# A change to a kernel

A Trainium2 kernel in raw Bass. Each change is traced through the code before it is run; then its result is given, and at the end why.

## The inputs

From the reference program:

~~~python
D_MODEL = 1024
BATCH = 1
SEQ = 512
DEPTH = 2
CTX_LEN = 256
GRID_W = 64
D_MIX = D_MODEL
D_CONV = D_MIX // 2
CONV_WIDTH = 31
H_MLSTM = 4
D_MLSTM = D_MIX - D_CONV
HD_MLSTM = D_MLSTM // H_MLSTM
MLSTM_CHUNK = 64
N_GATES = 4
EVEN_IN = 2 * D_CONV + 4 * D_MLSTM + N_GATES * H_MLSTM
D_POOL = D_MIX // 4
POOL_WINDOWS = (2, 4, 8, 16)
POOL_GROUP = D_POOL // len(POOL_WINDOWS)
HEAD_DIM = 128
N_Q_HEADS = (D_MIX - D_POOL) // HEAD_DIM
N_KV_HEADS = 2
Q_PER_KV = N_Q_HEADS // N_KV_HEADS
D_Q = N_Q_HEADS * HEAD_DIM
D_KV = N_KV_HEADS * HEAD_DIM
ODD_IN = D_POOL + D_Q + 2 * D_KV
Q_BLOCK = 128
ROPE_THETA = 10000.0
D_FF = 256 * ((8 * D_MODEL // 3 + 255) // 256)
FFN_CONV_WIDTH = 3
N_EVEN = (DEPTH + 1) // 2
N_ODD = DEPTH // 2
EPS = 1e-6
ADA_STD = 0.5
kernel_name = 'hybrid_conv_mlstm_pool_gqa_dit_block'
~~~

The reference program's inputs, by name, type and shape:

~~~text
x: float32 [1, 512, 1024]
c: float32 [1, 1024]
ctx: float32 [1, 256, 1024]
c_ctx: float32 [1024]
ada_w: float32 [2, 1024, 6144]
ada_b: float32 [2, 6144]
mix_pre_g: float32 [2, 1024]
mix_post_g: float32 [2, 1024]
ffn_pre_g: float32 [2, 1024]
ffn_post_g: float32 [2, 1024]
ffn_w_in: float32 [2, 1024, 5632]
ffn_conv_w: float32 [2, 3, 2816]
ffn_w_out: float32 [2, 2816, 1024]
even_w_in: float32 [1, 1024, 3088]
even_w_out: float32 [1, 1024, 1024]
conv_dw_w: float32 [1, 31, 512]
conv_ln_g: float32 [1, 512]
conv_ln_b: float32 [1, 512]
mlstm_gate_b: float32 [1, 4, 4]
mlstm_norm_g: float32 [1, 512]
odd_w_in: float32 [1, 1024, 1536]
odd_w_out: float32 [1, 1024, 1024]
pool_w: float32 [1, 4, 64, 64]
pool_scale: float32 [1, 256]
q_norm_g: float32 [1, 128]
k_norm_g: float32 [1, 128]
~~~

## The kernel

This version passes the check below. Parts that the changes do not touch are left out, as marked.

~~~python
from collections import namedtuple
from contextlib import ExitStack
import numpy as np
import concourse.bass as bass
from concourse import mybir
F32 = mybir.dt.float32
F32R = mybir.dt.float32r
ALU = mybir.AluOpType
ACT = mybir.ActivationFunctionType
AX = mybir.AxisListType
P = 128
D = 1024
KD = D // P
LAT = 512
CTX = 256
T = LAT + CTX
NT = T // P
NL = LAT // P
# ... lines 19 to 27 left out
N_Q, N_KV = 6, 2
WINDOWS = (2, 4, 8, 16)
FFN_GROUPS = (8, 8, 6)
SEGS = {T: ((0, LAT), (LAT, T)), LAT: ((0, LAT),)}
# ... lines 32 to 41 left out
class Steps:
    def __init__(self, eng, sem):
        self.eng, self.sem, self.count, self.reg, self.per, self.first = eng, sem, 0, None, 0, 0
# ... lines 45 to 52 left out
    def loop(self, reg, per):
        self.reg, self.per, self.first = reg, per, self.count
    def end(self, trips):
        assert self.count - self.first == self.per, (self.count - self.first, self.per)
        self.count = self.first + self.per * trips
# ... lines 58 to 60 left out
def plan():
    order = [("cond", 1, 0), ("vec", 1, 0), ("xt", 1, 0), ("ada", 1, 0), ("conv", 4, 2), ("gate", 1, 2), ("qkov", 7, 2),
             ("turned", 2, 0), ("o", 1, 2), ("mlstm", 2, 0), ("out0", 1, KD)]
    for l in range(2):
        if l:
            order += [("in1", 4, 2), ("kin", 1, 2), ("vin", 1, 2), ("att", 2, 0), ("out1", 1, KD)]
        for g, size in enumerate(FFN_GROUPS):
# ... lines 68 to 97 left out
SEGMENTS = (((0, 0, 1, None), (0, 1, 3, FIRST), (1, 0, 1, SECOND), (1, 1, 3, THIRD), (2, 0, 1, FOURTH), (2, 1, 2, None)),
            ((0, 0, 1, None), (0, 1, FFN_GROUPS[0] // 2 - 1, None))
            + tuple((g, 0, size // 2, None) for g, size in enumerate(FFN_GROUPS) if g))
# ... lines 101 to 104 left out
def mlstm_steps():
    steps, e = [], 0
    for s in ORDER:
# ... lines 108 to 111 left out
        steps.append([(e + n, x) for n, x in enumerate(of_tile)])
# ... lines 113 to 119 left out
ITEMS = [("S", 0, q) for q in range(6)]
ITEMS += [("X", h - 1, 0) if q == "X" else ("S", h, q) for h in range(1, HEADS) for q in (0, 1, 2, 3, 4, 5, "X")]
PAIRS = {"out0": (2, 0, 1, 3), "out1": (1, 2, 0, 3)}
def build(nc, a, out):
    U, G, N_GRANULES = plan()
    TOK = token_stages()
    ctx = ExitStack()
    with ctx:
        used = {}
        def sem(name):
            if name not in used:
                used[name] = ctx.enter_context(nc.semaphore(name))
            return used[name]
# ... lines 133 to 135 left out
        def place(name, shape, dt=F32, offset=None):
            size = int(np.prod(shape[1:])) * (2 if dt == mybir.dt.bfloat16 else 4)
            if offset is None:
                offset = at[0]
                at[0] += (size + 31) // 32 * 32
                assert at[0] <= top, (name, at[0] - top)
            assert offset + size <= top, name
            return nc.alloc_sbuf_tensor_at(name, shape, dt, offset=offset)
# ... lines 144 to 171 left out
        A0 = at[0]
# ... lines 173 to 203 left out
        hid = place("hid", [P, 8, T], offset=A0 + 24576)
        xn = [place(f"xn{b}", [P, D], offset=SCR + 4096 * b) for b in range(2)]
        tb = [place(f"tb{b}", [P, KD, P], offset=A0 + 18432 + 24576 * b) for b in range(2)]
        junk = place("junk", [P, 512], offset=A0 + 22528)
        junk_x = place("junk_x", [P, D], mybir.dt.bfloat16, offset=A0 + 47104)
        junk_0 = place("junk_0", [P, D], offset=H0)
        gates = [place("gates00", [P, 2, D], offset=A0), place("gates01", [P, 2, D], offset=ADA),
                 place("gates10", [P, 1, D], offset=ADA + 1024), place("gates11", [P, 1, D], offset=ADA + 5120)]
        ada_0 = place("ada_0", [P, 6, KD, 2 * P], offset=A0)
        ada_p1 = place("ada_p1", [P, 2, 2, 256], offset=W_EDGE)
        h_32 = [place(f"h_32{k}", [P, T], offset=H0 + (KD + k) * T * 4) for k in range(KD)]
        xT = place("xT", [P, KD, T], offset=A0 + 49152)
        vrows = place("vrows", [P, 6, P], offset=W_LO + 3 * 4096)
        ada_c = place("ada_c", [P, 4, 512], offset=A0 + 36864)
        ada_acc = place("ada_acc", [P, 512], offset=SCR + 6176)
        ada_d = place("ada_d", [P, 512], offset=SCR + 8224)
        ada_r = place("ada_r", [P, 512], offset=SCR + 8192)
        sums_last = [place("sums_last0", [P, 512], offset=(U0 + 3 * U_LEN * 4 + 31) // 32 * 32),
                     place("sums_last1", [P, 512], offset=W_EDGE + 1024 + (U_LEN * 4 + 31) // 32 * 32)]
        sums_even = [[ada_c[:, 2 * q + e, :] for e in range(2)] for q in range(2)]
        ada_e = place("ada_e", [P, 2, 512], offset=W_EDGE)
        sums_of = [ada_acc[:, :], ada_d[:, :]]
        sums_beside = {"out0": [[ada_s[:, e, x_, :] for x_ in range(2)] for e in range(2)], "down00": [sums_of, [ada_e[:, x_, :] for x_ in range(2)]]}
        inb = place("inb", [P, 8, LAT], offset=A0)
# ... lines 228 to 234 stand in the diff
        rotw = place("rotw", [P, P], offset=A0 + 32768)
        icnt = place("icnt", [P, 2, LAT], offset=A0 + 34304)
        poolw = place("poolw", [P, 2, P], offset=A0 + 38400)
        PW = LAT + 16
        pu = place("pu", [P, 2, PW], offset=A0 + 39424)
        ps2 = place("ps2", [P, 2, PW], offset=A0 + 43648)
        ps4 = place("ps4", [P, 2, PW], offset=A0 + 47872)
        asq = place("asq", [P, 2, T], offset=A0 + 52096)
        adiag = place("adiag", [P, 2, T], offset=A0 + 58240)
        swapped = place("swapped", [P, 2, 2, LAT], offset=A0 + 74624)
        rot_gain = small[:, 8:10]
        rt1 = place("rt1", [P, 2, LAT], offset=A0 + 64384)
        ptile = place("ptile", [P, 2, T], offset=A0 + 68480)
        pT = place("pT", [P, 2, T], offset=A0 + 74624)
        acol = place("acol", [P, 36], offset=ADA)
        arow = place("arow", [P, 24, 4], offset=ADA + 256)
        acc = ctx.enter_context(nc.psum_tensor("acc", [P, 2, 2, 2 * 512], F32))
        m_dram = nc.dram_tensor("m_rows", (2, HEADS, T), F32, kind="Internal").ap()
        g_dram = nc.dram_tensor("g_rows", (6, D), F32, kind="Internal").ap()
        ada0_in = [sem(f"ada0_in{q}") for q in range(8)]
        ada0_sums, ada0_rows, ada0_cols = sem("ada0_sums"), sem("ada0_rows"), sem("ada0_cols")
        x_in = [sem(f"x_in{j}") for j in range(NT)]
        ada1_sums, ada1_cols, mods0 = sem("ada1_sums"), sem("ada1_cols"), sem("mods0")
        raw_full = [sem("raw_full0"), sem("raw_full1")]
# ... lines 259 to 271 left out
        def psum_free(eng, u, i=0):
            eng.wait_ge(set_free[u % 2], u // 2 + 1 + i)
# ... lines 274 to 344 left out
        def load_vectors(eng, first, end):
            for q in range(first, end):
# ... lines 347 to 356 left out
        def load_token(sp, name, w, first, k):
# ... lines 358 to 360 left out
            sp.dma_start(raw[:, n % 2].rearrange("p (k a) c -> p k (a c)", k=2),
                         w[:, first + 2 * pair_of(name, g):first + 2 * pair_of(name, g) + 2, 512 * a:512 * a + 512]
# ... lines 363 to 369 left out
        def _(sp):
            sp.dma_start(ident[:, :], a["identity"]).then_inc(sem("ident_in"), 16)
            for s, name in enumerate(("c", "c_ctx")):
# ... lines 373 to 378 left out
            def load_ada_0(first, end):
                for pos in range(first, end):
# ... lines 381 to 398 left out
            for part in range(2):
                n = G["gate"] + part
                sp.wait_ge(low, n + 3)
                for q, (dst, src) in enumerate(((0, 4), (4, 12), (32, 0), (36, 8))):
# ... lines 403 to 434 left out
            def load_beside(name, w, first, order):
                seq, l, cols = BESIDE[name]
                for what, k in order:
                    if what == "k":
                        load_token(sp, name, w, first, k)
# ... lines 440 to 450 left out
            for l in range(2):
                if l:
# ... lines 453 to 466 left out
                    load_unit(sp, G["vin"], w, 1280)
# ... lines 468 to 480 left out
                for g, off, count, chunks in SEGMENTS[l]:
                    first, name, w = firsts[g], f"down{l}{g}", w_ffn_out[l]
                    if chunks:
# ... lines 484 to 492 left out
                        for j, c in enumerate(chunks):
                            load_ada(sp, c.seq, 1, c.per_cols * i + c.cols, i, c.per_seq)
                            if last:
                                for k in (2 * j, 2 * j + 1):
                                    load_token(sp, name, w, first, k)
                            else:
                                load_up(g, off + count, j)
                    elif ahead:
# ... lines 501 to 518 left out
                    if name in BESIDE:
                        load_beside(name, w, first, (("c", 0), ("k", 4), ("k", 5), ("c", 1), ("k", 6), ("k", 7)))
                    else:
                        for k in range(begun, FFN_GROUPS[g]):
                            load_token(sp, name, w, first, k)
# ... lines 524 to 561 left out
        def product(pe, u, n, rhs, ready, segs=SEGS[T], i=0, ada=None, of=None, halves=(0, 1), amid=None, apart=True):
            s = u % 2
            psum_free(pe, u, i)
            passes = [(seg,) for seg in reversed(segs)] if apart else [segs]
            for e, spans in enumerate(passes):
                for part in range(2):
# ... lines 568 to 570 left out
                    for kk in range(4):
# ... lines 572 to 574 left out
                        for m in halves:
                            c = slice(m * P, (m + 1) * P)
                            for q, (w, x_) in enumerate(((w_hi, rhs[0]), (w_hi, rhs[1]), (w_lo, rhs[0]))):
# ... lines 578 to 585 left out
        def first_products(pe, u, n, rhs, segs, ready, between):
            for e, (t0, t1) in enumerate(segs):
                for x in range(2):
                    s = (u + x) % 2
                    if not e:
                        psum_free(pe, u + x)
                    for part in range(2):
# ... lines 593 to 597 left out
                        for kk in range(4):
                            k = 4 * part + kk
                            for m in range(2):
                                c = slice(m * P, (m + 1) * P)
                                for q, (w, x_) in enumerate(((0, rhs[0]), (0, rhs[1]), (1, rhs[0]))):
# ... lines 603 to 616 left out
        def token_step(pe, name, lhs, a, g, j):
            half, m_ = TOK[name].half, G[name] + a * TOK[name].half + g
            for kk in range(2):
                k = 2 * pair_of(name, g) + kk
                for q, (w, x_) in enumerate(((w_hi, lhs[0]), (w_lo, lhs[0]), (w_hi, lhs[1]))):
# ... lines 622 to 627 left out
        def last_tile(pe, name, lhs, j):
            half = TOK[name].half
            for c in range(2):
                if c:
                    pe.wait_ge(tile_free, TOK[name].tiles + 3)
                for g in range(half):
                    m_ = G[name] + half + g
                    for kk in range(2):
                        k = 2 * pair_of(name, g) + kk
                        for q, (w, x_) in enumerate(((w_hi, lhs[0]), (w_lo, lhs[0]), (w_hi, lhs[1]))):
# ... lines 638 to 641 left out
        def token_products(pe, name, lhs, ready, freed=None, amid=None, begun=False):
            t, d, n = TOK[name], U[name], G[name]
            nt, half = t.nt, t.half
            if not freed and not begun:
                psum_free(pe, d)
            for a in range(2):
                if a and t.edge:
                    for j in range(nt):
# ... lines 650 to 652 left out
                        elif j >= 2:
# ... lines 654 to 696 left out
        def _(pe):
            def always(k):
                pass
            def transpose(dst, src, rows_=P):
                return nc.tensor.transpose(dst, src, ident[0:rows_, 0:rows_])
# ... lines 702 to 708 left out
            psum_free(pe, U["cond"])
# ... lines 710 to 712 left out
            psum_free(pe, u)
            psum_free(pe, U["vec"])
            def turn_vectors():
                pe.wait_ge(sem("vec_in"), 16 * N_VECTORS)
                for b, (n, col) in enumerate(((92, 0), (84, 92), (66, 176), (66, 242), (124, 308))):
# ... lines 718 to 739 left out
            def ada_1_cols():
                pe.wait_ge(ada1_sums, 1)
                psum_free(pe, v)
# ... lines 743 to 779 left out
            psum_free(pe, u)
            pe.wait_ge(sem("rows_ready"), 1)
            for x_, row in enumerate((5, 0, 3, 4)):
# ... lines 783 to 786 left out
            for j in range(NT):
                if j == 3:
                    u += 1
                    psum_free(pe, u)
# ... lines 791 to 793 left out
            def conv_mean():
                psum_free(pe, U["mlstm"])
                pe.wait_ge(sem("conv_done"), 1)
                for t in range(4):
                    for (t0, t1), c in zip(SEGS[T], (HALF, U_CTX)):
# ... lines 799 to 823 left out
            for z, (kind, hd, q) in enumerate(ITEMS):
# ... lines 825 to 827 left out
                if z >= 2:
                    was, of, q_ = ITEMS[z - 2]
                    if was == "S":
                        pe.wait_ge(sem("p_ready"), 16 * of + STEPS[q_][-1][0] + 1)
                    else:
                        pe.wait_ge(sem("merged_ready"), of + 1)
                elif not z:
# ... lines 835 to 837 left out
                if kind == "S":
                    for t0, t1 in (SEGS[T] if ORDER[q] >= NL else SEGS[LAT]):
# ... lines 840 to 853 left out
                if not z:
                    pe.wait_ge(sem("ln_sq_summed"), 1)
                    for t0, t1 in SEGS[T]:
                        last = nc.tensor.matmul(acc[:, 1, 1, t0:t1], ones[:, :], ln_sq[0][:, t0:t1], start=True, stop=True)
                    last.then_inc(sem("ln_var"), 1)
                    psum_free(pe, U["mlstm"] + 1)
# ... lines 860 to 873 left out
            def ffn(l, edge, tokens):
                segs, nt = SEGS[tokens], tokens // P
# ... lines 876 to 906 left out
            def keys_turned(m):
                pe.wait_ge(sem("asq_ready"), N_Q + m + 1)
                for j in range(NT):
                    to = bank(own, m, 1)[:, j * P:(j + 1) * P] if j < 4 else bank(other, 1, 1)[:, (2 * m + j - 4) * P:(2 * m + j - 3) * P]
                    last = transpose(to, asq[:, m, j * P:(j + 1) * P])
                last.then_inc(sem("asq_used"), 1)
            def heads_01():
                q = TOK["down02"].chain + NT
                pe.wait_ge(t_ready, KD + q)
                pe.wait_ge(t_other, q)
                pe.wait_ge(sem("rotw_in"), 16)
                nc.tensor.matmul(bank(own, 0, 1)[:, 0:2], rotw[:, :], vec1[:, 82:84], start=True, stop=True)
                squares_turned(0, other)
            def heads_23():
                pe.wait_ge(sem("gain_taken"), 1)
                squares_turned(1, own)
            def heads_45():
                psum_free(pe, U["vin"])
                pe.wait_ge(sem("sums_taken"), 1)
                squares_turned(2, other)
            product(pe, U["in1"] + 2, G["in1"] + 4, h, always, segs=SEGS[LAT], amid=heads_01)
            product(pe, U["in1"] + 3, G["in1"] + 6, h, always, segs=SEGS[LAT], amid=heads_23)
            tile_wait("down02", 2)
            pe.wait_ge(sem("sums_taken"), 2)
            product(pe, U["kin"], G["kin"], h, always, amid=heads_45)
            def scores(n):
# ... lines 933 to 946 stand in the diff
            pe.wait_ge(low, n + 6)
            pe.wait_ge(sem("sums_taken"), 3)
            for j in range(NT):
                c = slice((j % 4) * 256, (j % 4) * 256 + 256)
                for k in range(KD):
                    slot = (n + k // 4) % 4
                    for q, (w, x) in enumerate(((w_hi, h_hi), (w_hi, h_lo), (w_lo, h_hi))):
                        last = nc.tensor.matmul(acc[:, u % 2, j // 4, c], x[:, k, j * P:(j + 1) * P], w[:, slot, k % 4, :],
                                                start=(k == 0 and q == 0), stop=(k == KD - 1 and q == 2))
                if j == 3:
                    last.then_inc(sem("v_tiles"), 1)
                if j == NT - 1:
                    last.then_inc(unit_done, 1)
                if j == 0:
                    psum_free(pe, U["att"])
                    pe.wait_ge(sem("pooled"), 1)
                    for m in range(2):
                        last = nc.tensor.matmul(bank(own, m, 0), poolw[:, m, :], pu[:, m, 8:8 + LAT], start=True, stop=True)
                    last.then_inc(sem("pool_full"), 1)
                    keys_turned(0)
                if j == 1:
# ... lines 968 to 984 stand in the diff
                if hd >= 2 and i == 0:
                    pe.wait_ge(h_ready, HEADS + hd - 1)
                c = (hd % 2) * 512 + i * P
                for j in range(NT):
                    last = nc.tensor.matmul(acc[:, 1, 1, c:c + P], v1[:, j, (hd // 3) * HD:(hd // 3 + 1) * HD],
                                            pT[:, n % 2, j * P:(j + 1) * P], start=(j == 0), stop=(j == NT - 1))
# ... lines 991 to 1005 stand in the diff
                    for j in (n % 2, n % 2 + 2):
# ... lines 1007 to 1013 stand in the diff
            token_products(pe, "out1", h, lambda k: pe.wait_ge(h_ready, HEADS + k - 1) if k >= 2 else pe.wait_ge(sem("pool_low"), 1),
                           begun=True)
            ffn(1, "out1", LAT)
        @block.scalar
        def _(act):
            sa = Steps(act, sem("act_step"))
            mods_flat = mods[:, :, :, :, :].rearrange("p l c k s -> p l (c k) s")
            def take_high(n, i=0):
                if n >= N_GRANULES:
                    return
                act.wait_ge(raw_full[n % 2], loaded(n, i))
                dst = w_of(n)[0]
                nc.scalar.activation(dst, raw[:, n % 2], ACT.Copy).then_inc(high, 1)
            def unit_high(n, i=0):
                take_high(n, i)
                take_high(n + 1, i)
            def take_ada(l, u, c, i=0):
                bias = (vec0, vec1)[l]
                nv = len(c.vectors)
                for q in range(4):
                    t = 4 * c.cols + q + 4 * c.per_cols * i
                    at_ = 1008 + nv * q
                    dst = mods_flat[:, l, bass.ds(t, 1), :] if nv == 2 else mods_flat[:, l, bass.ds(t, 1), c.vectors[0]]
                    src = acc[:, u % 2, 0, at_:at_ + nv]
# ... lines 1038 to 1073 left out
            def token_part(name, a):
                t, n = TOK[name], G[name]
                for g in range(t.half):
                    granule_used(act, name, a * t.half + g)
                    take_high(n + a * t.half + g + 4)
            def edge(name, l, comp):
# ... lines 1080 to 1082 left out
                for g in range(name == "out0", half - 1):
                    granule_used(act, name, g)
                    take_high(n + g + 4)
# ... lines 1086 to 1088 left out
                take_high(n + half + 3)
                if on:
                    take_high(n + half + 4)
                nc.scalar.activation(mark[:, 5:6], eps[:, 0:1], ACT.Sqrt)
                act.wait_ge(y_eps, EDGES.index(name) + 1)
                for j in range(nt):
                    if j == nt - 1 and name == "down02":
                        for g in range(1, half):
                            granule_used(act, name, half + g)
                            take_high(n + half + g + 4)
                    q = t.chain + j
                    if not on and j == nt - 1:
                        for c, to in enumerate((ysq[:, j, 1:2], xsq[:, NT - 1:NT])):
                            act.wait_ge(sem("quarter_summed"), c + 1)
                            k = slice(512 + 256 * c, 768 + 256 * c)
# ... lines 1104 to 1114 left out
                    if j == nt - 1 and name != "down02":
                        for g in range(1, half - 1):
                            granule_used(act, name, half + g)
                            take_high(n + half + g + 4)
# ... lines 1119 to 1122 left out
                        take_high(n + 2 * half + 3)
# ... lines 1124 to 1165 left out
            def first_high(p):
                act.wait_ge(mods0, p + 1)
                for k in (2 * p, 2 * p + 1):
                    for s_, (t0, t1) in enumerate(SEGS[T]):
# ... lines 1170 to 1184 left out
            take_high(0)
            ada_0_rows(3)
            take_high(1)
# ... lines 1188 to 1190 left out
            unit_high(2)
            act.wait_ge(sem("conv_zero"), 1)
            for i in range(2):
# ... lines 1194 to 1199 left out
                unit_high(n + 4)
# ... lines 1201 to 1204 left out
                for (t0, t1), c in zip(SEGS[T], (U_LAT, U_CTX)):
# ... lines 1206 to 1208 left out
                unit_high(n + 4)
# ... lines 1210 to 1215 left out
            unit_high(G["gate"] + 4)
# ... lines 1217 to 1222 left out
            for j in range(7):
# ... lines 1224 to 1231 left out
                if j < 6:
                    unit_high(G["qkov"] + 2 * j + 4)
# ... lines 1234 to 1245 left out
            unit_high(G["qkov"] + 2 * 6 + 4)
            def load_table(f, c):
                nc.scalar.activation(mark[:, c:c + 1], eps[:, 0:1], f)
            def exps(hd, q, first, end):
                if q == 0 and not first:
                    act.wait_ge(sem(f"m_in{hd % 2}"), 16 * (hd // 2 + 1))
                for e, (d, t0, t1) in STEPS[q][first:end]:
# ... lines 1253 to 1261 left out
            conv_segs = tuple(zip(SEGS[T], (HALF, U_CTX)))
# ... lines 1263 to 1272 left out
            def conv_root():
                load_table(ACT.Sqrt, 13)
                act.wait_ge(sem("ln_var"), 1)
                for t0, t1 in SEGS[T]:
# ... lines 1277 to 1279 left out
            def conv_silu(first):
                for t in (first, first + 1):
# ... lines 1282 to 1291 left out
            def head_squares(hd, first=0, end=NT):
                act.wait_ge(sem("h_summed"), hd + 1)
                for j in range(first, end):
# ... lines 1295 to 1305 left out
            for kind, hd, q in ITEMS:
                if kind == "S":
# ... lines 1308 to 1313 left out
                    if (hd, q) == (0, 1):
                        unit_high(G["o"] + 4)
# ... lines 1316 to 1337 left out
            take_high(G["out0"] + 4)
            head_out(HEADS - 1)
            def ffn(l, tokens):
                segs = SEGS[tokens]
                first_pair = FT // 2 * l
                act.wait_ge(sem("pads_zero"), l + 1)
                for g, off, count, chunks in SEGMENTS[l]:
                    with turns(act, count) as i:
                        u, n, pair = U[f"up{l}{g}"] + 2 * off, G[f"up{l}{g}"] + 4 * off, first_pair + sum(FFN_GROUPS[:g]) // 2 + off
                        if n in early:
                            take_high(n + 4)
# ... lines 1349 to 1353 left out
                        if n not in early:
                            take_high(n + 4, i)
                        take_high(n + 5, i)
# ... lines 1357 to 1363 left out
                        unit_high(n + 4, i)
# ... lines 1365 to 1374 left out
            def query_high(v):
                act.wait_ge(sem("rotated"), 2 * v + 2)
                nc.scalar.activation(q_hi[v][:, :, :], inb[:, 2 + 2 * v:4 + 2 * v, :], ACT.Copy).then_inc(sem("q_high"), 1)
            def square_heads(first_tile, end_tile):
                for m in range(first_tile, end_tile):
                    if m >= 2:
                        act.wait_ge(sem("asq_used"), m - 1)
                    src, tokens = (inb[:, 2 + m, :], LAT) if m < N_Q else (kT[:, m - N_Q, :], T)
                    nc.scalar.activation(asq[:, m % 2, 0:tokens], src, ACT.Square).then_inc(sem("asq_ready"), 1)
            for j in range(4):
                u, n = U["in1"] + j, G["in1"] + 2 * j
                psum_full(act, u)
                for m in range(2):
                    last = nc.scalar.activation(inb[:, 2 * j + m, :], bank(u % 2, m, 0), ACT.Copy)
                last.then_inc(set_free[u % 2], 1)
                if j:
                    psum_read(act, u)
                    square_heads(2 * j - 2, 2 * j)
                    unit_high(n + 4)
# ... lines 1394 to 1396 left out
                else:
                    take_high(n + 4)
                    tile_half("down02", NL, 1, 0)
                    take_high(n + 5)
# ... lines 1401 to 1404 left out
            psum_full(act, u)
            nc.scalar.activation(kT[:, :, :], acc[:, u % 2, :, 0:T], ACT.Copy).then_inc(set_free[u % 2], 1)
            psum_read(act, u)
            square_heads(N_Q, N_Q + N_KV)
            unit_high(G["kin"] + 4)
            act.wait_ge(recip, 1)
            nc.scalar.activation(acol[:, :], acol[:, :], ACT.Sqrt).then_inc(root, 1)
            u = U["vin"]
            act.wait_ge(sem("v_tiles"), 1)
            nc.scalar.activation(v1[:, 0:4, :], acc[:, u % 2, 0, :].rearrange("p (j c) -> p j c", c=256), ACT.Copy
                                 ).then_inc(sem("v_taken"), 1)
            nc.scalar.activation(mark[:, 6:7], eps[:, 0:1], ACT.Exp)
            act.wait_ge(sem("pool_taken"), 1)
            def pool_high():
                nc.scalar.activation(h_hi[:, 0:2, 0:LAT], ps2[:, :, 0:LAT], ACT.Copy).then_inc(sem("pool_high"), 1)
            def head_high(hd):
                if hd < N_Q - 1:
                    act.wait_ge(sem("pv_done"), NL * (hd + 1))
                else:
                    psum_full(act, U["att"] + 1)
                c = (hd % 2) * 512
                nc.scalar.activation(h_hi[:, 2 + hd, 0:LAT], acc[:, 1, 1, c:c + 512], ACT.Copy).then_inc(sem("o_high"), 1)
            def turned_copy(n):
                act.wait_ge(sem("pT_full"), n + 1)
# ... lines 1429 to 1439 stand in the diff
                                     scale=acol[:, n:n + 1], accum_out=arow[:, n, 2:3]).then_inc(sem("score_exp"), 1)
                if n == 0:
# ... lines 1442 to 1454 stand in the diff
            head_high(N_Q - 1)
            edge("out1", 1, 3)
            ffn(1, LAT)
        @block.vector
        def _(dve):
            sd = Steps(dve, sem("dve_step"))
            mods_flat = mods[:, :, :, :, :].rearrange("p l c k s -> p l (c k) s")
            def vt(out_, in0, in1, op):
                return nc.vector.tensor_tensor(out_, in0, in1, op)
            def ada_sums(c, of, i=0, first=0, end=KD):
                seq, nv = c.seq, len(c.vectors)
                def used(k):
                    return 4 * seq + 5 + k // 2 + 4 * c.per_seq * i
                for k in range(first, end):
                    if k % 2 == 0:
                        dve.wait_ge(ada_full[k // 2], 16 * (seq + 1) + 16 * c.per_seq * i)
                    for e, x_ in enumerate(c.vectors):
                        w, scale = ada_w[:, k // 2, k % 2, :], cond[:, k, x_:x_ + 1]
                        if not k:
                            ins = nc.vector.tensor_scalar(of[e], w, scale, None, ALU.mult)
                        else:
                            if k % 2 == 0:
                                dve.wait_ge(ada_used, used(k - 1))
                            else:
# ... lines 1479 to 1484 left out
            def take_low(n, i=0):
                if n < N_GRANULES:
                    dve.wait_ge(high, n + 1 + 4 * i)
                    hi, lo = w_of(n)
                    vt(lo, raw[:, n % 2], hi.bitcast(F32), ALU.subtract).then_inc(low, 1)
            def unit_low(n, i=0):
                take_low(n, i)
                take_low(n + 1, i)
# ... lines 1493 to 1516 left out
            def tile_low(name, j):
                dve.wait_ge(t_high, KD + TOK[name].chain + j + 1)
                c = slice(j * P, (j + 1) * P)
                vt(h_lo[:, :, c], tb[j % 2][:, :, :], h_hi[:, :, c].bitcast(F32), ALU.subtract).then_inc(h_tile, 1)
            def summed(name, g, a, j):
# ... lines 1522 to 1529 left out
                elif g:
# ... lines 1531 to 1537 left out
            def beside_taken(name):
# ... lines 1539 to 1541 left out
                k = slice(4 * cols, 4 * cols + 8)
# ... lines 1543 to 1549 left out
            def first_half(name, g):
                t, n = TOK[name], G[name]
                for m in range(t.half - 1):
                    if name in BESIDE and m % 2 == 0:
                        ada_sums(Chunk((0, 1), BESIDE[name][0] + m // 2, 0, 0, 0), sums_beside[name][m // 2])
                    take_low(n + m + 4)
                if name in BESIDE:
                    beside_taken(name)
            def token_part(name, g, a):
                t, n = TOK[name], G[name]
                if a:
                    for m in range(t.half - 1):
                        take_low(n + t.half + m + 4)
# ... lines 1563 to 1566 left out
                take_low(n + a * t.half + t.half + 3)
            def edge(name, l, comp, rows_in):
# ... lines 1569 to 1583 left out
                for j in range(nt):
                    summed(name, 2, 0, j)
                    if name == "out0" and j == 1:
                        take_low(n + half + 3)
# ... lines 1588 to 1590 left out
                if name != "out0":
                    take_low(n + half + 3)
                if on:
                    take_low(n + half + 4)
# ... lines 1595 to 1616 left out
                def last_added(j):
                    q = t.chain + j
                    dve.wait_ge(x_new, q)
                    for c in range(2):
                        k = slice(512 + 256 * c, 768 + 256 * c)
# ... lines 1622 to 1639 left out
                for j in range(nt):
                    if j == nt - 1 and name == "down02":
                        for m in range(1, half - 1):
                            take_low(n + half + m + 4)
# ... lines 1644 to 1650 left out
                    if mixer and j == nt - 1:
                        added(j)
                        take_low(n + half + 5)
                        normed(j)
                        take_low(n + half + 6)
                        tile_half(name, j - 1, l, comp)
                        take_low(n + 2 * half + 3)
# ... lines 1658 to 1682 left out
                take_low(n + 2 * half + 3)
# ... lines 1684 to 1689 left out
                for j in range(NL, nt):
                    tile_half(name, j, l, comp)
                    take_low(n + 2 * half + j)
# ... lines 1693 to 1714 left out
            def first_mods(p):
                u = U["ada"]
                k = slice(2 * p, 2 * p + 2)
                if p == 3:
                    psum_full(dve, u)
                elif p == 1:
# ... lines 1721 to 1736 left out
                for kk in (2 * p, 2 * p + 1):
                    for s, (t0, t1) in enumerate(SEGS[T]):
# ... lines 1739 to 1741 left out
            def first_low(p):
                for k in (2 * p, 2 * p + 1):
                    dve.wait_ge(t_ready, k + 1)
                    dve.wait_ge(t_high, k + 1)
                    vt(h_lo[:, k, :], h_32[k][:, :], h_hi[:, k, :].bitcast(F32), ALU.subtract).then_inc(h0_ready, 1)
# ... lines 1747 to 1757 left out
            take_low(0)
# ... lines 1759 to 1761 left out
            take_low(1)
# ... lines 1763 to 1765 left out
            unit_low(2)
            taps_len = LAT + HALF + CTX
            def gate_inputs(first):
                for t in (first, first + 1):
                    for (t0, t1), c in zip(SEGS[T], (U_LAT, U_CTX)):
                        last = vt(conv_u[:, t + 1, c:c + t1 - t0], conv_u[:, t + 1, c:c + t1 - t0], sig_b[:, t, t0:t1], ALU.mult)
                last.then_inc(sem("sig_used"), 1)
            def conv_pair(t, lows):
                dve.wait_ge(sem("sig_used"), t // 2 + 1)
                sd.wait()
                for w in range(TAPS):
                    if w in lows:
                        unit_low(lows[w])
                    if (t, w) in ((2, 8), (2, 16)):
                        ada_sums(EVEN[2], sums_even[0], first=0 if w == 8 else 4, end=4 if w == 8 else KD)
# ... lines 1781 to 1790 left out
            unit_low(4)
# ... lines 1792 to 1798 left out
            lat, con = slice(0, LAT), slice(LAT, T)
            dve.wait_ge(sem("gate_log"), 1)
            sd.done(nc.vector.scalar_tensor_tensor(r8[0], r8[0], 0.0, r8[1], ALU.min, ALU.subtract))
# ... lines 1802 to 1811 left out
            sd.done(nc.vector.scalar_tensor_tensor(r8[5], r8[2], b_i, r8[3], ALU.add, ALU.subtract))
            sd.done(nc.vector.scalar_tensor_tensor(r8[0], r8[2], b_i, r8[4], ALU.add, ALU.subtract))
# ... lines 1814 to 1820 left out
            unit_low(16)
# ... lines 1822 to 1824 left out
            conv_segs = tuple(zip(SEGS[T], (HALF, U_CTX)))
# ... lines 1826 to 1839 left out
            unit_low(26)
# ... lines 1841 to 1850 left out
            def conv_low(t):
                dve.wait_ge(sem("conv_high"), t + 1)
                for (t0, t1), c in conv_segs:
                    last = vt(h_lo[:, t, t0:t1], conv_t[t][:, c:c + t1 - t0], h_hi[:, t, t0:t1].bitcast(F32), ALU.subtract)
                last.then_inc(sem("conv_low"), 1)
            def head_low(hd):
                dve.wait_ge(sem("mix_high"), hd + 1)
                vt(h_lo[:, 4 + hd, :], merged[hd][:, :], h_hi[:, 4 + hd, :].bitcast(F32), ALU.subtract).then_inc(h_ready, 1)
# ... lines 1859 to 1861 left out
            def weighted(z, hd, q, first, end):
                nonlocal masked
                for e, (d, t0, t1) in STEPS[q][first:end]:
# ... lines 1865 to 1921 left out
            for z, (kind, hd, q) in enumerate(ITEMS):
# ... lines 1923 to 1931 left out
                if (hd, q) == (0, 1):
                    unit_low(28)
# ... lines 1934 to 1943 left out
                if hd == HEADS - 1 and q in (1, 3):
                    ada_sums(beside[0], sums_e[0], first=q // 2, end=q // 2 + 1)
# ... lines 1946 to 1954 left out
            ada_sums(beside[0], sums_e[0], first=2, end=4)
            head_normed(last)
            ada_sums(beside[0], sums_e[0], first=4, end=6)
            conv_low(2)
            conv_low(3)
            take_low(G["out0"] + 4)
            ada_sums(beside[0], sums_e[0], first=6)
            psum_full(dve, U["mlstm"] + 1)
            for m in range(2):
                c = slice(m * T // 2, (m + 1) * T // 2)
# ... lines 1965 to 1969 left out
            take_low(G["out0"] + 5)
            nc.vector.tensor_copy(mark[:, 3:4], ident[:, 0:1]).then_inc(set_free[0], 1)
            nc.vector.tensor_copy(mark[:, 4:5], ident[:, 0:1]).then_inc(set_free[1], 1)
            ada_sums(beside[1], sums_e[1], first=2)
            take_low(G["out0"] + 6)
# ... lines 1975 to 1981 left out
            def ffn(l, tokens):
                segs = tuple(zip(SEGS[tokens], (G_LAT, G_CTX)))
# ... lines 1984 to 1986 left out
                for g, off, count, chunks in SEGMENTS[l]:
                    tile, pair = sum(FFN_GROUPS[:g]) + 2 * off, FT // 2 * l + sum(FFN_GROUPS[:g]) // 2 + off
                    with turns(dve, count) as i:
# ... lines 1990 to 1995 left out
                        if n in early:
                            take_low(n + 4)
# ... lines 1998 to 2020 left out
                        if n not in early:
                            take_low(n + 4, i)
                        take_low(n + 5, i)
# ... lines 2024 to 2034 left out
                        vt(hid_lo[:, k, 0:tokens], hid_, hid_hi[:, k, 0:tokens].bitcast(F32), ALU.subtract
                           ).then_inc(sem("hid_ready"), 1)
                        unit_low(n + 4, i)
# ... lines 2038 to 2056 left out
            sd.done(nc.vector.tensor_copy(pu[:, :, 8:8 + LAT], inb[:, 0:2, :]))
# ... lines 2058 to 2061 left out
            unit_low(n + 6)
            c8 = slice(8, 8 + LAT)
# ... lines 2064 to 2066 left out
            def head_means(pair, s_):
# ... lines 2068 to 2073 left out
                means(slice(8 * pair, 8 * pair + 8))
            def key_means():
                dve.wait_ge(sem("asq_used"), 8)
                cols = acol[:, NL * N_Q:36].rearrange("p (m j) -> p m j", m=2)
# ... lines 2078 to 2080 left out
                means(slice(NL * N_Q, 36))
            def rotary(v, m):
                if not m:
                    dve.wait_ge(sem(f"swapped_in{v}"), 32)
                    dve.wait_ge(sem("asq_ready"), 2 * v + 2)
                    if v:
                        dve.wait_ge(sem("rotated"), 2 * v)
                x_ = inb[:, 2 + 2 * v + m, :] if v < 3 else kT[:, m, 0:LAT]
# ... lines 2089 to 2099 left out
                vt(x_, x_, rt1[:, m, :], ALU.add).then_inc(sem("rotated"), 1)
            def query_low(v):
                dve.wait_ge(sem("q_high"), v + 1)
                vt(q_lo[:, 2 * v:2 * v + 2, :], inb[:, 2 + 2 * v:4 + 2 * v, :], q_hi[v][:, :, :].bitcast(F32), ALU.subtract
                   ).then_inc(sem("q_split"), 1)
            dve.wait_ge(sem("tab_in"), 16 * 6)
            dve.wait_ge(sem("asq_used"), 2)
            nc.vector.tensor_copy(rot_gain, bank(own, 0, 1)[:, 0:2]).then_inc(sem("gain_taken"), 1)
            head_means(0, other)
            dve.wait_ge(sem("gain_taken"), 1)
            sd.wait()
            rotary(0, 0)
            rotary(0, 1)
            unit_low(n + 8)
            sd.wait()
            sd.done(vt(ps2[0:64, 0, c8], ps2[0:64, 0, c8], icnt[0:64, 0, :], ALU.mult))
            sd.done(vt(ps2[64:128, 0, c8], ps4[64:128, 0, c8], icnt[64:128, 0, :], ALU.mult))
            sd.done(vt(ps2[:, 1, 4:PW - 3], ps4[:, 1, 2:PW - 5], ps4[:, 1, 6:PW - 1], ALU.add))
            head_means(1, own)
            rotary(1, 0)
            rotary(1, 1)
            unit_low(n + 10)
            sd.wait()
            sd.done(vt(ps4[:, 1, c8], ps2[:, 1, 4:4 + LAT], ps2[:, 1, 12:12 + LAT], ALU.add))
            sd.wait()
            sd.done(vt(ps4[64:128, 1, c8], ps4[64:128, 1, c8], icnt[64:128, 1, :], ALU.mult))
            sd.done(vt(ps4[0:64, 1, c8], ps2[0:64, 1, c8], icnt[0:64, 1, :], ALU.mult))
            sd.wait()
            vt(pu[:, 0, c8], ps2[:, 0, c8], pu[:, 0, c8], ALU.subtract)
            vt(pu[:, 1, c8], ps4[:, 1, c8], pu[:, 1, c8], ALU.subtract).then_inc(sem("pooled"), 1)
            query_low(0)
            query_low(1)
            head_means(2, other)
            rotary(2, 0)
            rotary(2, 1)
            dve.wait_ge(sem("pool_full"), 1)
            for m in range(2):
                last = nc.vector.tensor_scalar(ps2[:, m, 0:LAT], bank(own, m, 0), vec1[:, 80 + m:81 + m], None, ALU.mult)
            last.then_inc(sem("pool_taken"), 1)
            rotary(3, 0)
            rotary(3, 1)
            sd.done(nc.vector.tensor_scalar(kT[:, :, LAT:T], kT[:, :, LAT:T], vec1[:, 83:84], None, ALU.mult))
            key_means()
            dve.wait_ge(sem("sums_done"), 4)
            nc.vector.reciprocal(acol[:, :], acol[:, :]).then_inc(recip, 1)
            dve.wait_ge(root, 1)
            for m in range(2):
                c = NL * N_Q + NT * m
                vt(adiag[:, m, :].rearrange("p (j t) -> p j t", t=P), ident[:, :].unsqueeze(1).to_broadcast([P, NT, P]),
                   acol[:, c:c + NT].unsqueeze(2).to_broadcast([P, NT, P]), ALU.mult).then_inc(
# ... lines 2150 to 2163 stand in the diff
                vt(h_lo[:, 2 + hd, 0:LAT], acc[:, 1, 1, c:c + 512], h_hi[:, 2 + hd, 0:LAT].bitcast(F32), ALU.subtract
                   ).then_inc(h_ready, 1)
            def score_bias(n):
                dve.wait_ge(sem("score_full"), n + 1)
                sd.done(nc.vector.reduce_max(arow[:, n, 0:1], acc[:, 0, n % 2, 0:T], AX.X))
                sd.wait()
                nc.vector.tensor_scalar(arow[:, n, 1:2], arow[:, n, 0:1], acol[:, n:n + 1], -1.0, ALU.mult, ALU.mult
# ... lines 2171 to 2184 stand in the diff
            dve.wait_ge(sem("pool_high"), 1)
            vt(h_lo[:, 0:2, 0:LAT], ps2[:, :, 0:LAT], h_hi[:, 0:2, 0:LAT].bitcast(F32), ALU.subtract).then_inc(sem("pool_low"), 1)
            unit_low(G["vin"] + 4)
            head_low(N_Q - 1)
            dve.wait_ge(h_ready, HEADS + N_Q)
            nc.vector.tensor_copy(mark[:, 7:8], ident[:, 0:1]).then_inc(set_free[0], 1)
            nc.vector.tensor_copy(mark[:, 8:9], ident[:, 0:1]).then_inc(set_free[1], 1)
            edge("out1", 1, 3, 80)
            ffn(1, LAT)
            edge("down12", 1, 0, 96)
        @block.gpsimd
        def _(pool):
            nc.gpsimd.memset(mark[:, 9:10], 0.0).then_inc(low, 4)
            nc.gpsimd.memset(mark[:, 10:11], 0.0).then_inc(ada_used, 4)
            pool.wait_ge(h0_ready, KD)
            for first, end in ((0, U_LAT), (U_LAT + LAT, U_CTX), (U_CTX + CTX, U_LEN)):
                ins = nc.gpsimd.memset(conv_u[:, :, first:end], 0.0)
            ins.then_inc(sem("conv_zero"), 1)
            pool.wait_ge(unit_done, U["turned"] + 1)
            pool.wait_ge(sem("m_out"), 32)
            nc.gpsimd.memset(v_tok[:, :, :, HD:VW], 1.0).then_inc(sem("v_ones"), 1)
            for kind, hd, q in ITEMS:
                if kind == "S":
                    s_tile = ORDER[q]
# ... lines 2209 to 2216 left out
            for v in range(4):
# ... lines 2218 to 2220 left out
                x_ = inb[:, 2 + 2 * v:4 + 2 * v, :] if v < 3 else kT[:, :, 0:LAT]
# ... lines 2222 to 2226 left out
def constants():
# ... lines 2228 to 2239 left out
    for g, w in enumerate(WINDOWS):
# ... lines 2241 to 2256 left out
~~~

## The check

Each version is built for the chip and then run in the instruction-level simulator with its race detector on. The run must end, and the outputs must be finite and agree with the reference within bounds. A version can fail by a data race, a semaphore race, a deadlock, NaN or inf, wrong values, a read of memory that it has not written, or a refusal by the build. The simulator fills memory that was never written with NaN and refuses most reads of bytes that still belong to an earlier tile. The race detector takes semaphore waits and drains, with what follows from them, as order. Queue order serves between TensorE's matmuls and transposes, except in the row-tile case below; on another engine it does not order a compute instruction's write after an earlier compute instruction's read, whatever the distance. It also counts as data races, when nothing orders them, two engines on one PSUM bank and 32-partition quadrant, reads included; two matmuls from different row tiles of one tiling mode into one bank and quadrant; and two Pool instructions in which different Q7 cores both read or both write the same 16 partitions, the cores being counted from each operand's start partition. A wait on an engine's compute instruction covers its earlier compute instructions. Most reads of SBUF or PSUM bytes last written under another tensor's name are refused, padding included.

## Change 1, to the kernel above

~~~diff
--- before.py
+++ after.py
@@ -228,7 +228,7 @@
         q_hi = [place(f"q_hi{v}", [P, 2, LAT], F32R, offset=(A0, W_EDGE, W_EDGE + 4096)[v]) for v in range(3)]
         q_lo = place("q_lo", [P, N_Q, LAT], F32R, offset=A0 + 4096)
         k_hi = place("k_hi", [P, N_KV, T], F32R, offset=ADA + 9216)
-        k_lo = place("k_lo", [P, N_KV, T], F32R, offset=A0 + 16384)
+        k_lo = [place(f"k_lo{kv}", [P, T], F32R, offset=A0 + (28672, 19456)[kv]) for kv in range(N_KV)]
         kT = place("kT", [P, N_KV, T], offset=A0 + 16384)
         v1 = place("v1", [P, NT, N_KV * HD], offset=A0 + 22528)
         rope = place("rope", [P, 2, LAT], offset=A0 + 28672)
@@ -933,14 +933,22 @@
                 hd, i = divmod(n, NL)
                 if n >= 2:
                     pe.wait_ge(sem("score_exp"), n - 1)
-                if not i and hd % 2 == 0:
+                c, kv = slice(i * P, (i + 1) * P), hd // 3
+                if not n:
+                    pe.wait_ge(sem("k_scaled"), 1)
+                    pe.wait_ge(sem("rotated"), 2)
+                    for t0, t1 in SEGS[T]:
+                        last = nc.tensor.matmul(acc[:, 0, 0, t0:t1], inb[:, 2, c], kT[:, 0, t0:t1], start=True, stop=True)
+                    last.then_inc(sem("score_full"), 1)
+                    return
+                if i == (n == 1) and hd % 2 == 0:
                     pe.wait_ge(sem("q_split"), hd // 2 + 1)
-                if not i and hd % 3 == 0:
+                if i == (n == 1) and hd % 3 == 0:
                     pe.wait_ge(sem("k_split"), hd // 3 + 1)
-                c, kv = slice(i * P, (i + 1) * P), hd // 3
                 for t0, t1 in SEGS[T]:
-                    for x, (q_, k_) in enumerate(((q_hi[hd // 2][:, hd % 2, c], k_hi), (q_lo[:, hd, c], k_hi), (q_hi[hd // 2][:, hd % 2, c], k_lo))):
-                        last = nc.tensor.matmul(acc[:, 0, n % 2, t0:t1], q_, k_[:, kv, t0:t1], start=(x == 0), stop=(x == 2))
+                    for x, (q_, k_) in enumerate(((q_hi[hd // 2][:, hd % 2, c], k_hi), (q_lo[:, hd, c], k_hi), (q_hi[hd // 2][:, hd % 2, c], None))):
+                        k_part = k_[:, kv, t0:t1] if k_ else k_lo[kv][:, t0:t1]
+                        last = nc.tensor.matmul(acc[:, 0, n % 2, t0:t1], q_, k_part, start=(x == 0), stop=(x == 2))
                 last.then_inc(sem("score_full"), 1)
             u, n = U["vin"], G["vin"]
             psum_free(pe, u)
@@ -968,17 +976,22 @@
                     keys_turned(1)
                 if j == 3:
                     pe.wait_ge(sem("pool_taken"), 1)
-                    pe.wait_ge(sem("kdiag_ready"), 2)
                     for m in range(2):
+                        pe.wait_ge(sem("kdiag_ready"), m + 1)
                         for t0, t1 in SEGS[T]:
                             last = nc.tensor.matmul(acc[:, own, m, t0:t1], ones[:, :], adiag[:, m, t0:t1], start=True, stop=True)
-                    last.then_inc(sem("kb_full"), 1)
+                        last.then_inc(sem("kb_full"), 1)
                 if j == 4:
                     pe.wait_ge(sem("v_taken"), 1)
                     scores(0)
             u = U["att"]
-            psum_free(pe, u + 1)
-            scores(1)
+            def turned_probs(n):
+                pe.wait_ge(sem("pn_ready"), n + 1)
+                if n >= 1:
+                    pe.wait_ge(sem("pT_ready"), n)
+                for j in range(NT):
+                    last = transpose(acc[:, 1, 0, j * P:(j + 1) * P], ptile[:, n % 2, j * P:(j + 1) * P])
+                last.then_inc(sem("pT_full"), 1)
             def weighted_values(n):
                 hd, i = divmod(n, NL)
                 pe.wait_ge(sem("pT_ready"), n + 1)
@@ -991,15 +1004,15 @@
                 if n < N_Q * NL - 1:
                     last.then_inc(sem("pv_done"), 1)
                 return last
-            for n in range(N_Q * NL):
+            turned_probs(0)
+            psum_free(pe, u + 1)
+            scores(1)
+            scores(2)
+            weighted_values(0)
+            for n in range(1, N_Q * NL):
                 if n + 2 < N_Q * NL:
                     scores(n + 2)
-                pe.wait_ge(sem("pn_ready"), n + 1)
-                if n >= 1:
-                    pe.wait_ge(sem("pT_ready"), n)
-                for j in range(NT):
-                    last = transpose(acc[:, 1, 0, j * P:(j + 1) * P], ptile[:, n % 2, j * P:(j + 1) * P])
-                last.then_inc(sem("pT_full"), 1)
+                turned_probs(n)
                 if n + 2 >= N_Q * NL:
                     pe.wait_ge(low, G["out1"] + 5)
                     pe.wait_ge(h_ready, HEADS + 2)
@@ -1007,7 +1020,7 @@
                         last = token_step(pe, "out1", h, 0, 0, j)
                     if n == N_Q * NL - 1:
                         last.then_inc(part_used, 1)
-                if n >= 1:
+                if n >= 2:
                     weighted_values(n - 1)
             last = weighted_values(N_Q * NL - 1)
             last.then_inc(unit_done, 2)
@@ -1429,11 +1442,14 @@
                 if n >= 2:
                     act.wait_ge(sem("pv_done"), n - 1)
                 nc.scalar.activation(pT[:, n % 2, :], acc[:, 1, 0, 0:T], ACT.Copy).then_inc(sem("pT_ready"), 1)
-            for kv in range(N_KV):
+            def key_high(kv):
                 act.wait_ge(sem("k_scaled"), kv + 1)
                 nc.scalar.activation(k_hi[:, kv, :], kT[:, kv, :], ACT.Copy).then_inc(sem("k_high"), 1)
+            key_high(0)
             for n in range(N_Q * NL):
-                if n >= 2:
+                if n == 1:
+                    turned_copy(0)
+                if n >= 3:
                     turned_copy(n - 2)
                 act.wait_ge(sem("score_max"), n + 1)
                 nc.scalar.activation(ptile[:, n % 2, :], acc[:, 0, n % 2, 0:T], ACT.Exp, bias=arow[:, n, 1:2],
@@ -1442,13 +1458,15 @@
                     psum_full(act, u)
                     nc.scalar.activation(v1[:, 4:6, :], acc[:, u % 2, 1, 0:512].rearrange("p (j c) -> p j c", c=256), ACT.Copy
                                          ).then_inc(set_free[u % 2], 1)
-                elif n == 1:
+                elif n == 5:
+                    key_high(1)
+                elif n in (7, 9):
+                    take_high(G["vin"] + 4 + (n - 7) // 2)
+                elif n == 11:
                     query_high(2)
-                elif n == 2:
-                    unit_high(G["vin"] + 4)
-                elif n == 3:
+                elif n == 13:
                     pool_high()
-                elif n % NL == 2:
+                elif n % NL == 2 and n > 2:
                     head_high(n // NL - 1)
             turned_copy(N_Q * NL - 2)
             turned_copy(N_Q * NL - 1)
@@ -2150,14 +2168,15 @@
                        sem("kdiag_ready"), 1)
             sd.done(nc.vector.tensor_scalar(acol[:, 0:NL * N_Q], acol[:, 0:NL * N_Q], scale, None, ALU.mult))
             sd.wait()
-            dve.wait_ge(sem("kb_full"), 1)
             dve.wait_ge(sem("rotated"), 8)
             for kv in range(N_KV):
+                dve.wait_ge(sem("kb_full"), kv + 1)
                 vt(kT[:, kv, :], kT[:, kv, :], acc[:, own, kv, 0:T], ALU.mult).then_inc(sem("k_scaled"), 1)
-            for kv in range(N_KV):
+            def key_low(kv):
                 dve.wait_ge(sem("k_high"), kv + 1)
-                vt(k_lo[:, kv, :], kT[:, kv, :], k_hi[:, kv, :].bitcast(F32), ALU.subtract).then_inc(sem("k_split"), 1)
-            unit_low(n + 12)
+                vt(k_lo[kv][:, :], kT[:, kv, :], k_hi[:, kv, :].bitcast(F32), ALU.subtract).then_inc(sem("k_split"), 1)
+            key_low(0)
+            first = n + 12
             def head_low(hd):
                 dve.wait_ge(sem("o_high"), hd + 1)
                 c = (hd % 2) * 512
@@ -2171,14 +2190,20 @@
                                         ).then_inc(sem("score_max"), 1)
             score_bias(0)
             for n in range(N_Q * NL):
-                if n + 1 < N_Q * NL:
+                if 1 <= n < N_Q * NL - 1:
                     score_bias(n + 1)
                 dve.wait_ge(sem("score_exp"), n + 1)
                 sd.done(nc.vector.reciprocal(arow[:, n, 3:4], arow[:, n, 2:3]))
                 sd.wait()
                 nc.vector.tensor_scalar(ptile[:, n % 2, :], ptile[:, n % 2, :], arow[:, n, 3:4], None, ALU.mult
                                         ).then_inc(sem("pn_ready"), 1)
-                if n == 4:
+                if n == 0:
+                    score_bias(1)
+                if n == 6:
+                    key_low(1)
+                if n in (8, 9):
+                    take_low(first + n - 8)
+                if n == 12:
                     query_low(2)
                 if n % NL == 3 and n > NL:
                     head_low(n // NL - 1)
~~~

### Trace

1. Hunks in order.
   - Placement: `k_lo` becomes two [P,T] tensors, at A0+28672 and A0+19456.
   - PE `scores`: n=0 becomes one fp32 matmul per segment of `inb[:, 2, c]` by `kT[:, 0]`. The split waits move to n=1, and `k_lo` is indexed by head.
   - PE `kb`: `kdiag_ready` and `kb_full` are now counted per m.
   - PE order: `turned_probs(0)` runs before `psum_free(pe, u + 1)`, then `scores(1)`, `scores(2)`, `weighted_values(0)`. The loop starts at 1.
   - ACT: `key_high(0)` is early and `key_high(1)` is at n=5. The raw-weight copies are at 7 and 9, `query_high(2)` at 11 and `pool_high` at 13. `turned_copy(0)` is at n=1.
   - DVE: `k_scaled` waits for `kb_full` per kv, with `key_low(0)` early, `key_low(1)` at n=6 and `take_low` at 8 and 9. `query_low(2)` is at 12, and `score_bias(1)` comes after `pn_ready` 1.

2. Byte ranges.
   - `kT` is 2·768·4 = 6144 bytes, A0+16384..22528, so `kT[:,1]` is 19456..22528.
   - `k_lo1` is 3072 bytes, 19456..22528, exactly `kT[:,1]`.
   - `k_lo0` is 28672..31744, inside `rope` (28672..32768).
   - `inb` is [P,8,512], A0..A0+16384, with 2048 bytes per row.
   - `q_hi0` is A0..4096 and `q_lo` is A0+4096..16384.

3. Does `k_lo0` overwrite a `rope` still needed? The printed user of the rotary work is `rotary` on DVE, whose last instruction increments `rotated`. DVE executes `dve.wait_ge(sem("rotated"), 8)` before `key_low(0)`. That wait covers the earlier DVE instructions, so the table is finished with. The inner rotary lines are left out, but `rotary` is a DVE function.

4. Does `k_lo1` hurt? `key_low(1)` reads `kT[:,1]` and writes the same elements in place. It waits for `k_high` 2, so ACT's read is finished. PE reads only `kT[:,0]` in fp32. This closes.

5. `kb` ordering. PE at j=3 issues m=0, `kb_full` 1, then m=1, `kb_full` 2. DVE's kv=0 reads `acc[:,own,0]` while PE writes `acc[:,own,1]`, which are different banks. `scores(0)` waits for `k_scaled` 1, which follows DVE's read of half 0. `scores(1)` waits for `k_split` 1, and `key_low(0)` stands after the `k_scaled` 2 instruction on DVE, which reads half 1. The wait covers that read.

6. Who writes the bytes of the new operand `inb[:, 2, c]` last? Row 2 of `inb` is A0+4096..6144, and `q_lo[:,0]` is also A0+4096..6144. DVE's `query_low(0)` is
`vt(q_lo[:, 2 * v:2 * v + 2, :], inb[:, 2 + 2 * v:4 + 2 * v, :], q_hi[v]..., ALU.subtract).then_inc(sem("q_split"), 1)`.
With v=0 it overwrites `inb[:,2:4]` in place with the low parts of heads 0 and 1.

7. When does that write happen relative to `scores(0)`? The DVE stream runs `pooled`, `query_low(0)`, `query_low(1)`, `head_means(2, other)`, `rotary(2, ...)`, `rotary(3, ...)`, `key_means()`, the diagonals, and then the `k_scaled` loop. The diff does not move `query_low(0)`. PE in `scores(0)` executes `pe.wait_ge(sem("k_scaled"), 1)`, an increment from much later in that stream. So at the fp32 matmul the write under `q_lo` is already complete on every schedule.
   Could a later line restore `inb[:,2]`? `rotary(2, ...)` writes `inb[:,6:8]`, and `rotary(3, ...)` writes `kT`. Neither touches row 2. The other new wait, `rotated` 2, only says that rotary(0) is finished, and it sets no upper limit. The matmul therefore reads `inb[:, 2, 0:128]` from bytes whose last writer is `q_lo`. The check refuses such a read; were it allowed, the query would be the rounding residue, which is wrong too.

8. Is there a race on these bytes instead? The `k_scaled` wait orders the DVE write before the PE read, since a wait on an instruction covers its earlier ones. No unordered pair arises here.

9. Does an earlier hang stop it reaching the read?
   - `scores(0)` at j=4 needs `v_taken`, given by ACT from `v_tiles` at PE j=3.
   - `k_scaled` 1 needs `kb_full` 1, which PE issues at j=3 after `kdiag_ready` 1 and `pool_taken`.
   - `pool_taken` comes from DVE before `rotary(3, 0)`.
   - `key_means` waits for `asq_used` 8, which PE supplies through `keys_turned` at j=0 and j=1.
   None of these depends on `scores(0)`, so it is reached.

10. The remaining order, first trips.
    - ACT: `key_high(0)` after `k_scaled` 1, exp 0 after `score_max` 1.
    - DVE: `key_low(0)`, `score_bias(0)`, then `pn_ready` 1, then `score_bias(1)`.
    - PE: `turned_probs(0)` needs `pn_ready` 1. Then `psum_free(pe, u + 1)` needs ACT's `v1[:, 4:6]` copy made at n=0, which does not need PE's next work.
    - `scores(1)` needs `q_split` 1 and `k_split` 1, and `scores(2)` needs `score_exp` 1. `weighted_values(0)` needs `pT_ready` 1, from ACT at n=1 after `pT_full` 1. No cycle forms.
    - `turned_probs(0)` writes `acc[:,1,0]`, which held `kb` for kv=0 (`own` is 1); DVE reads it in the instruction that gives `k_scaled` 1, which PE waited for in `scores(0)` at j=4.

11. Middle and last trips.
    - `scores(12)` is issued in PE trip 10 and needs `k_split` 2, from DVE trip 6 after `k_high` 2 at ACT n=5.
    - `scores(16)` is issued in trip 14 and needs `q_split` 3, from DVE trip 12 after ACT n=11.
    - ACT's 5, 7, 9, 11 and 13 never meet n%4==2, so `head_high(0)` is still at 6 and the last loop one at 22.
    - At n=2 ACT refills `ptile[:,0]`. Transpose 0 was waited for through `pT_full` 1 at n=1.
    - The `take_low` calls at 8 and 9 follow the `take_high` calls at 7 and 9.
    These close.

12. Weighing. The reordering and `k_lo` placement hold on the printed lines. The new fp32 query operand names `inb` after its bytes have become `q_lo`, on every schedule and at the first score product. The forecast is a refused read of bytes that hold another tensor's data, ahead of any comparison of values.

Verdict before the run: it reads memory that it has not written, or goes out of bounds (chance of passing: 4 in 100).

### Result

The version read memory that it had not written, or went out of bounds.

~~~text
RuntimeError: Attempt to read data for sbuf tensor inb_126 (id: 83) accessed memory that's potentially conflicting with
  - q_lo_130 (line 143, 
~~~

## Trying a fix

Steps 6 and 7 found this. The message names `inb_126` as the tensor read and `q_lo_130` as the one conflicting; it is cut after line 143. This repair keeps row 2 intact until `scores(0)` ends: `query_low(0)` moves, and `query_low(1)` follows to keep `q_split` in order.

~~~diff
--- before.py
+++ after.py
@@ -2146,6 +2146,4 @@
             vt(pu[:, 0, c8], ps2[:, 0, c8], pu[:, 0, c8], ALU.subtract)
             vt(pu[:, 1, c8], ps4[:, 1, c8], pu[:, 1, c8], ALU.subtract).then_inc(sem("pooled"), 1)
-            query_low(0)
-            query_low(1)
             head_means(2, other)
             rotary(2, 0)
@@ -2199,5 +2197,8 @@
                                         ).then_inc(sem("pn_ready"), 1)
                 if n == 0:
+                    query_low(0)
                     score_bias(1)
+                if n == 2:
+                    query_low(1)
                 if n == 6:
                     key_low(1)
~~~

`score_bias(0)` waits for `score_full` 1 before `query_low(0)` overwrites row 2, so the fp32 product reads the query. `scores(1)` gets `q_split` 1 before `score_bias(1)` needs its result; `scores(8)` in PE trip 6 gets `q_split` 2 from DVE trip 2. No cycle appears. The risk is a left-out waiter on `q_split`, or a second fault past the refused read; both look less likely than a pass. Chance of passing: 83 in 100.

The patched version deadlocked.

~~~text
DeadlockException: Deadlock detected!
simulate(): machine quiescent with 53 timeline(s) still parked — deadlock:
  core 0 I-12275: parked on SemWait { wait: SyncWait { sync_type: semaphore, id: 213, ant_name: Some("score_exp"), wait_mode: sem_ge_imm, wait_value: Some(9), wait_reg: None }, receive_overhead_ns: 7 }
  core 0 I-12277: parked on DeviceAcquire { device: Engine { engine: DVE, component: WAIT_STAGE }, role: OTHER, parts: DeviceParts { mask: 65535, mode: 0 } }
  core 0 I-12279: parked on DeviceAcquire { device: Engine { engine: DVE, component: WAIT_STAGE }, role: OTHER, parts: DeviceParts { mask: 65535, mode: 0 } }
  core 0 I-12281: parked on DeviceAcquire { device: Engine { engine: DVE, component: WAIT_STAGE }, role: OTHER, parts: DeviceParts { mask: 65535, mode: 0 } }
[cut]
~~~

### A second try, on top of the first

The refused read is gone; a deadlock that it hid now shows. The cut message has DVE parked on `score_exp` at 9, its trip 8. ACT gives that count in trip 8, but in trip 7 it calls `take_high(G["vin"] + 4)`, which waits for `raw_full`. The slot is `raw[:, n % 2]`, shared with granule `G["vin"] + 2`, so likely the left-out load waits for that granule's low part. `first` is that granule, and DVE takes it only in trip 8, after `score_exp` 9. ACT waits for DVE and DVE for ACT. The change set this off by replacing `unit_low(n + 12)` before the loop with trips 8 and 9. A repair must release both slots earlier; trips 4 and 5 keep the low parts deferred and precede ACT trips 7 and 9.

~~~diff
--- before.py
+++ after.py
@@ -2203,6 +2203,6 @@
                 if n == 6:
                     key_low(1)
-                if n in (8, 9):
-                    take_low(first + n - 8)
+                if n in (4, 5):
+                    take_low(first + n - 4)
                 if n == 12:
                     query_low(2)
~~~

DVE trip 4 needs `score_exp` 5 and trip 5 needs 6, both given before ACT trip 7, so granules `G["vin"] + 2` and `+ 3` release their slots before ACT wants the next two. Their high parts were made before the loop, so the cycle is cut. `key_low(1)` stays at trip 6, ahead of `scores(12)`. A later fault hidden by the deadlock, in the unrun trips or left-out loads, is the remaining risk; a pass is likelier. Chance of passing: 84 in 100.

The patched version passed the check.

The pass confirms the two moves together: the query splits after `score_bias(0)`, and the low parts at trips 4 and 5. The patched version was not run on a chip. Both faults are cured; the place of `query_low(0)` and `query_low(1)` before the loop is given up. The first try's "No cycle appears" holds only for the query waits: the deferred low parts made a cycle. Nor was moving `query_low(0)` forced, since `q_lo` on bytes apart from `inb` would keep row 2 intact too. "A repair must release both slots earlier" is false: moving ACT's `take_high` calls later, past `score_exp` 9, could also break the cycle. The printed wait on `score_exp` at 9 names no engine: PE's `scores(10)` waits for that count too, and DVE is inferred from the lines held at its wait stage. No wait of ACT is in the printed part, and the link through the left-out load is a guess that the pass fits.

## Why change 1 failed

The rule is the check's: most reads of bytes last written under another tensor's name are refused, this matmul's read of `inb` among them. Before the change `scores(0)` read `q_hi` and `q_lo`, never `inb`, so splitting in place was harmless. A chip would be harmed: the code gives it the rounding residue as query, hence wrong scores for head 0's first block (not run).

The second fault is a wait cycle. A granule's raw slot must not be loaded again before its low part is taken. Where the load waits for that, the low part may not wait for anything that stands behind the high copy of the granule two later. `unit_low(n + 12)` before the loop kept to that order.

The trace in hindsight. The forecast was right about the first failure. Steps 6 and 7 decided it: shared bytes, and `query_low(0)` complete before `k_scaled` 1.

Step 11 is false at "The `take_low` calls at 8 and 9 follow the `take_high` calls at 7 and 9". With `in1` 8 granules and `kin` 2, `first` = G["in1"]+12 = G["vin"]+2, whose high copies come from `unit_high(G["kin"] + 4)`. The calls at 7 and 9 take G["vin"]+4 and +5, a different pair. "These close" missed the deadlock that the first try's run showed, and step 12's "The reordering and `k_lo` placement hold" falls with it for the reordering.

The change's own result settles that PE reached `scores(0)`; later trips were first reached in the tries, and the patched version completed them.

To carry over. When a product is changed to read an operand's unsplit source, check whether the split can write over that source before the product has read it. When high and low weight copies move apart, match granule numbers and the two `raw` slots, not just trip numbers.
